# Transformer block with mixed attention branches and product-key expert layers

A Trainium2 kernel in raw Bass, and a series of changes to it. Each change is traced through the code, then its result is given.

The kernel programs each engine's queue by hand: the tensor engine does projections, transposes and scores, the scalar engine does activations and many PSUM copies, and the vector engine does norms, softmax arithmetic and top-16 selection. Most matmul results go through five PSUM banks taken in turn; `open_bank` waits until the bank's previous job is drained, and `bank_filled` and `bank_drained` semaphores pass each job to its reader and back. Weights stream through the four slots of `wring`, where `weights_in` semaphores announce a load and `unit_begun` tells the loader which units have started. After the first block's attention come four phases of expert iterations, and `PLAN` lists the background steps that the engines run between those iterations. Counts on `x_ready`, `rows_normed`, `inv_rms` and similar semaphores order the residual tiles between engines.

## The inputs

The reference program's inputs, by name, type and shape:

~~~text
x: float32 [1, 256, 1024]
p: float32 [1, 1, 256, 256]
norm_mix: float32 [1, 1024]
w_in: float32 [1, 1024, 5888]
qk_norm_na: float32 [1, 2, 64]
na_rel_bias: float32 [1, 8, 15, 31]
qk_norm_dil: float32 [1, 2, 64]
w_branch_na: float32 [1, 512, 1024]
w_branch_dil: float32 [1, 256, 1024]
w_out: float32 [1, 1024, 1024]
norm_ffn: float32 [1, 1024]
peer_w_query: float32 [1, 1024, 2048]
peer_sub_keys: float32 [1, 2, 128, 128]
peer_expert_u: float32 [1, 16384, 1024]
peer_expert_v: float32 [1, 16384, 1024]
norm_ple: float32 [1, 1024]
w_ple_gate: float32 [1, 1024, 1024]
w_ple: float32 [1, 256, 1024]
meta_tokens_2: float32 [16, 1024]
norm1_g_2: float32 [1, 1024]
w_in_2: float32 [1, 1024, 3088]
w_gate_up_2: float32 [1, 16, 256]
b_gate_up_2: float32 [1, 256]
sb_norm_g_2: float32 [1, 512]
gla_norm_g_2: float32 [1, 512]
w_out_2: float32 [1, 1024, 1024]
norm2_g_2: float32 [1, 1024]
w_peer_q_2: float32 [1, 1024, 1024]
sub_keys1_2: float32 [1, 8, 128, 64]
sub_keys2_2: float32 [1, 8, 128, 64]
expert_u_2: float32 [1, 16384, 1024]
expert_v_2: float32 [1, 16384, 1024]
norm_f_g_2: float32 [1024]
~~~

## The kernel

This version passes the check below. Parts that the changes do not touch are left out, as marked.

~~~python
from contextlib import ExitStack
import numpy as np
import concourse.bass as bass
from concourse import mybir
F32 = mybir.dt.float32
U32 = mybir.dt.uint32
ALU = mybir.AluOpType
ACT = mybir.ActivationFunctionType
AX = mybir.AxisListType
P = 128
D = 1024
DC = D // P
TILES = 2
SEQ = TILES * P
EPS = 1e-6
NEG = -1e30
META = 16
HEAD = 64
NA_HEADS = 8
DIL_GROUPS, DIL_SLOTS = 3, 4
DIL_HEADS = DIL_GROUPS * DIL_SLOTS
GRID_W, GRID_ROWS = 64, SEQ // 64
NA_WIN_ROWS, NA_WIN_COLS = 8, 16
ROT_HALF = 8
ROPE_THETA = 500000.0
QK_HEADS = 2 * NA_HEADS + 2 * DIL_HEADS
PAIRS = QK_HEADS // 2
V_COLS = (NA_HEADS + DIL_HEADS) * HEAD
SB_HEADS = 8
GLA_HEADS, GLA_DK, GLA_DV = 4, 64, 128
RANK = 16
GLA_TAU = 16.0
LEVELS = 8
INTER, LAST = LEVELS, LEVELS + 1
PEER_HEADS, KEYS, TOPK = 8, 128, 16
SLOTS = PEER_HEADS * TOPK
EXPERTS = KEYS * KEYS
RING = 8
ITERS = SLOTS // RING
DVE_SLOTS = (3, 7)
PE_SLOTS = tuple(s for s in range(RING) if s not in DVE_SLOTS)
PHASES = 4
PAIR_HEADS = 2
PICKS = PEER_HEADS // PAIR_HEADS
PICK_ITERS = ITERS // PICKS
WSLOTS = 4
UNIT = 2048
BANKS = 5
OUT_BANK = BANKS
N_IN, N_BRANCH, N_OUT, N_Q1 = 23, 3, 4, 8
N_GATES = 8
ATT_UNITS = 4 + DIL_SLOTS
assert TILES * ATT_UNITS == 2 * N_GATES
N_FIRST = N_IN + N_BRANCH + N_OUT + N_Q1
N_TILE = 4 + 1 + 12 + 4 + 4
N_UNITS = N_FIRST + N_TILE
N_LOADS = N_FIRST + TILES * N_TILE
_at = 0
CONST = {}
# ... lines 60 to 64 left out
N_CONST = _at
def constants():
    c = np.zeros((P, N_CONST), np.float32)
    def put(name, a):
        lo, hi = CONST[name]
        c[:a.shape[0], lo:hi] = a.reshape(a.shape[0], hi - lo)
# ... lines 71 to 90 left out
    put("iota", np.tile(np.arange(TOPK, dtype=np.float32), (P, 1)))
# ... lines 92 to 106 left out
def build(nc, a, out):
    ctx = ExitStack()
    with ctx:
        def sb(name, shape, dt=F32):
            return ctx.enter_context(nc.sbuf_tensor(name, [P, *shape], dt))
        sems = {}
        def sem(name):
            if name not in sems:
                sems[name] = ctx.enter_context(nc.semaphore(name))
            return sems[name]
# ... lines 117 to 121 left out
        X = sb("X", [TILES, D])
# ... lines 123 to 150 left out
        def cst(name, rows=P):
            lo, hi = CONST[name]
            return const[0:rows, lo:hi]
# ... lines 154 to 209 left out
        acc = ctx.enter_context(nc.psum_tensor("acc", [P, 2, 512], F32))
        bank = [ctx.enter_context(nc.psum_tensor(f"bank{b}", [P, 512], F32)) for b in range(BANKS + 1)]
# ... lines 212 to 223 left out
        def filled(eng, name):
            b, turn = job[name]
            eng.wait_ge(sem(f"bank_filled{b}"), turn + 1)
            return bank[b]
        def drained(eng, name):
            b, turn = job[name]
            eng.wait_ge(sem(f"bank_drained{b}"), turn + 1)
        def drain_sem(name):
            return sem(f"bank_drained{job[name][0]}"), job[name][1] + 1
        def na_head(u, i):
            return 4 * (u // 2) + u % 2 + 2 * i
        NORMS = ["mix0", "mix1", "meta", "ffn0", "ffn1", "ple0", "n10", "n20", "ple1", "n11", "n21", "f0", "f1"]
        norm_no = {n: i for i, n in enumerate(NORMS)}
        GAIN_COL = {"mix": 0, "meta": 2, "ple": 1, "n1": 2}
        GAIN_ROW = {"ffn": 0, "n2": 1, "f": 2}
        def key_rows(k):
            return META if k == 0 else P
        def stick_tmp(k):
            return silu[0:META, :] if k == 0 else sb_tmp[:, k - 1, :]
        def norm_place(name):
            if name == "meta":
                return None, meta_x[0:META, :], meta_h[0:META, :], slice(0, META), META
            t = int(name[-1])
            return t, X[:, t, :], hn[:, t, :], slice(META + t * P, META + (t + 1) * P), P
        X_STATE = {"ffn0": 1, "ffn1": 2, "ple0": 3, "n10": 4, "n20": 5, "ple1": 6, "n11": 7, "n21": 8,
                   "f0": 9, "f1": 10}
        PHASE_TILE = [0, 1, 0, 1]
        PHASE_OPEN = [1, 3, 6, 9]
        def block2_steps(t):
            ple, n1, n2 = f"ple{t}", f"n1{t}", f"n2{t}"
            return {0: [("norm_rows", ple), ("norm_cols", ple), ("ple_gate", t, 0)],
# ... lines 255 to 267 left out
                    14: [("norm_cols", n2), ("query2", t, 0), ("query2", t, 1)],
                    15: [("pick_keys", 2 + t, 0), ("pick", 2 + t, 0)]}
        PLAN = [{} for _ in range(PHASES)]
        def plan(phase, steps):
            for turn, names in steps.items():
                PLAN[phase].setdefault(turn, []).extend(names)
        plan(0, {g - 1: [("query1", g)] for g in range(1, PICKS)})
        for g in range(1, PICKS):
            plan(0, {2 * g - 1: [("pick_keys", 0, g)], 2 * g: [("pick", 0, g)]})
        for g in range(PICKS):
            plan(0, {2 * g + 7: [("pick_keys", 1, g)], 2 * g + 8: [("pick", 1, g)]})
        plan(1, block2_steps(0))
        for phase in (2, 3):
            for g in range(1, PICKS):
                plan(phase, {3 * g - 2: [("pick_keys", phase, g)], 3 * g - 1: [("pick", phase, g)]})
        plan(2, block2_steps(1))
        plan(3, {6: [("final", 0)]})
        def segments(phase):
            turns_at = sorted(PLAN[phase])
            if turns_at[0]:
                yield [], 0, turns_at[0]
            for k, turn in enumerate(turns_at):
                yield PLAN[phase][turn], turn, turns_at[k + 1] if k + 1 < len(turns_at) else ITERS
        block = ctx.enter_context(nc.Block())
        @block.tensor
        def _(pe):
            units = [0]
            def unit():
                n = units[0]
                units[0] += 1
                pe.wait_ge(sem(f"weights_in{n % WSLOTS}"), 16 * (n // WSLOTS + 1))
                return wring[:, n % WSLOTS, :]
            def begun(ins):
                ins.then_inc(sem("unit_begun"), 1)
            def open_bank(name):
                b = place(name)
                n, turn = job[name]
                if turn:
                    pe.wait_ge(sem(f"bank_drained{n}"), turn)
                return b
            def fill(ins, name):
                ins.then_inc(sem(f"bank_filled{job[name][0]}"), 1)
            def turn_rows(name, src, rows, chunks=DC):
                for half in range(-(-chunks // 4)):
                    b = open_bank((name, half))
                    n = min(4, chunks - 4 * half)
                    for i in range(n):
                        c = 4 * half + i
                        ins = nc.tensor.transpose(b[:, i * rows:(i + 1) * rows], src[:, c * P:(c + 1) * P],
                                                  ident[0:rows, 0:rows])
                    fill(ins, (name, half))
            def norm(name):
                _, _, rows, _, n = norm_place(name)
                pe.wait_ge(sem("rows_normed"), norm_no[name] + 1)
                turn_rows(name, rows, n)
            def to_rows(b, lo, w, cols, n_cols=256, rows=None, first=None):
                m = cols.stop - cols.start
                wv = w.rearrange("p (c n) -> p c n", c=DC)
                for c in range(DC):
                    ins = nc.tensor.matmul(b[0:m, lo:lo + n_cols], hT[:, c, cols], wv[:, c, :],
                                           start=(c == 0), stop=(c == DC - 1))
                    if c == 0 and first:
                        begun(ins)
                return ins
            def to_cols(b, w, cols, first=True, at=0):
                m = cols.stop - cols.start
                wv = w.rearrange("p (c n) -> p c n", c=DC)
                for ct in range(2):
                    for c in range(DC):
                        ins = nc.tensor.matmul(b[:, at + ct * m:at + (ct + 1) * m], wv[:, c, ct * P:(ct + 1) * P],
                                               hT[:, c, cols], start=(c == 0), stop=(c == DC - 1))
                        if first and ct == 0 and c == 0:
                            begun(ins)
                return ins
            tile_cols = [slice(META + t * P, META + (t + 1) * P) for t in range(TILES)]
            both = slice(META, META + SEQ)
            pe.wait_ge(sem("ident_in"), 16)
            norm("mix0")
            norm("mix1")
            norm("meta")
            for t in range(TILES):
                drained(pe, (f"mix{t}", 1))
            def project_in(u):
                w = unit()
                for t in range(TILES):
                    name = ("in", u // 2, t)
                    if u % 2 == 0:
                        open_bank(name)
                    ins = to_rows(bank[job[name][0]], 256 * (u % 2), w, tile_cols[t], first=(t == 0))
                    if u % 2 or u == N_IN - N_GATES - 1:
                        fill(ins, name)
            def project_gate(g, t, w):
                fill(to_rows(open_bank(("gate", g, t)), 0, w, tile_cols[t], first=(t == 0)), ("gate", g, t))
            for u in range(N_IN - N_GATES):
                project_in(u)
            pe.wait_ge(sem("const_in"), 16)
            for t in range(TILES):
                pe.wait_ge(sem("qk_ready"), t + 1)
                turn_rows(("qkT", t), raw[:, t, :], P, PAIRS)
            for t in range(TILES):
                drained(pe, (("qkT", t), 4))
            def scores(n):
                t, u = divmod(n, ATT_UNITS)
                q_cols = slice(t * P, (t + 1) * P)
                for i in range(2 if u < 4 else 3):
# ... lines 373 to 380 left out
                    ins = nc.tensor.matmul(b[:, (i % 2) * SEQ:(i % 2 + 1) * SEQ], qkT[e:e + HEAD, qh // 2, q_cols],
                                           qkT[e:e + HEAD, kh // 2, :], start=True, stop=True)
                    if i == 1 or (u >= 4 and i == 2):
                        fill(ins, ("score", t, u, i // 2))
            def turn_probs(n):
                t, u = divmod(n, ATT_UNITS)
                pe.wait_ge(sem("prob_ready"), n + 1)
                turn_rows(("probT", t, u), prob[n % 2], P, 4 if u < 4 else 6)
            def weigh(n):
                t, u = divmod(n, ATT_UNITS)
                drained(pe, (("probT", t, u), 0 if u < 4 else 1))
                if n == 0:
                    drained(pe, ("in", 7, 1))
                if n == ATT_UNITS:
                    pe.wait_ge(sem("attn_ready"), 1)
# ... lines 396 to 411 left out
            for n in range(TILES * ATT_UNITS):
                turn_probs(n)
                if n % 2 == 0:
                    gate_unit = unit()
                project_gate(n // 2, n % 2, gate_unit)
                if n + 2 < TILES * ATT_UNITS:
# ... lines 418 to 422 left out
            for t in range(TILES):
                drained(pe, (("attnT", t), 1))
            for half in range(2):
                w = unit().rearrange("p (c n) -> p c n", c=4)
                for t in range(TILES):
                    b = open_bank(("na", half, t))
                    for c in range(4):
                        ins = nc.tensor.matmul(b[:, :], hT[:, c, tile_cols[t]], w[:, c, :], start=(c == 0), stop=(c == 3))
                        if c == 0 and t == 0:
                            begun(ins)
                    fill(ins, ("na", half, t))
            w = unit().rearrange("p (c n) -> p c n", c=2)
            for half in range(2):
                for t in range(TILES):
                    b = open_bank(("dil", half, t))
                    for c in range(2):
                        ins = nc.tensor.matmul(b[:, :], hT[:, 4 + c, tile_cols[t]], w[:, c, half * 512:(half + 1) * 512],
                                               start=(c == 0), stop=(c == 1))
                        if c == 0 and t == 0 and half == 0:
                            begun(ins)
                    fill(ins, ("dil", half, t))
            for t in range(TILES):
                pe.wait_ge(sem("merged"), t + 1)
                turn_rows(("mergedT", t), hn[:, t, :], P)
            for t in range(TILES):
                drained(pe, (("mergedT", t), 1))
            out_units = []
            for t in range(TILES):
                for half in range(2):
                    b = open_bank(("out1", half, t))
                    for u in range(2):
                        if t == 0:
                            out_units.append(unit())
                        ins = to_rows(b, 256 * u, out_units[2 * half + u], tile_cols[t], first=(t == (half + u > 0)))
                    fill(ins, ("out1", half, t))
            def query1(g):
                w = [unit() for _ in range(PAIR_HEADS)]
                for t in range(TILES):
                    if g == 0:
                        norm(f"ffn{t}")
                        drained(pe, (f"ffn{t}", 1))
                    b = open_bank(("query1", g, t))
                    for i in range(PAIR_HEADS):
                        ins = to_cols(b, w[i], tile_cols[t], first=(t == (i > 0)), at=2 * P * i)
                    fill(ins, ("query1", g, t))
                    if t == 0 and g == 0:
                        pick_keys(0, 0)
            def key_scores(phase, g):
                t = PHASE_TILE[phase]
                for half in range(2):
                    b = open_bank(("key", phase, g, half))
                    for i in range(PAIR_HEADS):
                        h = PAIR_HEADS * g + i
                        e = HEAD * half
                        if phase < 2:
                            q, k = qpT[:, 2 * h + half, t * P:(t + 1) * P], keys1[:, half, :]
                        else:
                            q, k = query2T[e:e + HEAD, h, :], keys2[e:e + HEAD, h, :]
                        ins = nc.tensor.matmul(b[:, i * P:(i + 1) * P], q, k, start=True, stop=True)
                    fill(ins, ("key", phase, g, half))
            def pick_keys(phase, g):
                if phase < 2:
                    drained(pe, ("query1", g, PHASE_TILE[phase]))
                elif g == 0:
                    drained(pe, ("query2", phase - 2, 1))
                key_scores(phase, g)
            pe.wait_ge(sem("small_in"), SMALL_IN)
            query1(0)
            def norm_cols(name):
                norm(name)
                drained(pe, (name, 1))
            def ple_gate_(t, half):
                name = ("ple_gate", t, half)
                b = open_bank(name)
                for u in range(2):
                    ins = to_rows(b, 256 * u, unit(), tile_cols[t], first=True)
                fill(ins, name)
            def ple_up(t):
                w = unit().rearrange("p (c n) -> p c n", c=2)
                for half in range(2):
                    b = open_bank(("ple", t, half))
                    for c in range(2):
                        ins = nc.tensor.matmul(b[:, :], pT[:, c, t * P:(t + 1) * P], w[:, c, half * 512:(half + 1) * 512],
                                               start=(c == 0), stop=(c == 1))
                        if c == 0 and half == 0:
                            begun(ins)
                    fill(ins, ("ple", t, half))
            def block2_cols(t):
                return slice(0, META + P) if t == 0 else tile_cols[t]
            def sbk_(t):
                for i in range(2):
                    fill(to_cols(open_bank(("sbk", t, i)), unit(), block2_cols(t)), ("sbk", t, i))
            def sbq_(t):
                b = open_bank(("sbq", t))
                for i in range(2):
                    ins = to_cols(b, unit(), tile_cols[t], at=2 * P * i)
                fill(ins, ("sbq", t))
            def low_rank(t):
                kc = block2_cols(t)
                b = open_bank(("lr", t))
                for c in range(DC):
                    ins = nc.tensor.matmul(b[0:RANK, 0:kc.stop - kc.start], w_lr[:, c, :], hT[:, c, kc], start=(c == 0), stop=(c == DC - 1))
                fill(ins, ("lr", t))
            def gla_keys(t):
                fill(to_cols(open_bank(("gk", t)), unit(), block2_cols(t)), ("gk", t))
                fill(to_cols(open_bank(("gq", t)), unit(), tile_cols[t]), ("gq", t))
            def gate_up(t):
                drained(pe, ("lr", t))
                b = open_bank(("z", t))
                ins = nc.tensor.matmul(b[:, 0:256], lrT[0:RANK + 1, META:META + P], w_gu[0:RANK + 1, :], start=True, stop=True)
# ... lines 533 to 537 left out
            def token_rows(name, t, meta):
                b = open_bank((name, t))
                bm = open_bank((name, "meta")) if meta else None
                for i in range(2):
                    w = unit()
                    ins = to_rows(b, 256 * i, w, tile_cols[t], first=True)
                    if i == 1:
# ... lines 545 to 549 left out
            def sbv_(t):
                token_rows("sbv", t, t == 0)
            def gv_(t):
                token_rows("gv", t, t == 0)
            def gr(t):
                token_rows("gr", t, False)
            def key_blocks(t):
                out = [(slice(0, META), 0, META)]
                return out + [(tile_cols[k], 1 + k, P) for k in range(t + 1)]
            def stick_scores(t, hg):
                if hg == 0:
                    drained(pe, ("sbq", t))
                    drained(pe, ("sbk", t, 1))
                e = HEAD * hg
                for k, (cols, _, n) in enumerate(key_blocks(t)):
# ... lines 565 to 584 left out
            def stick_out(t, hg):
                kbs = key_blocks(t)
                out_bank = open_bank(("stick_o", t)) if hg == 0 else bank[OUT_BANK]
                drained(pe, ("sbv", t))
                if t == 0:
                    drained(pe, ("sbv", "meta"))
                for k in range(len(kbs)):
                    drained(pe, ("stick_w", t, hg, k))
                for i in range(4):
                    h = 2 * i + hg
# ... lines 595 to 602 left out
            def gla_start(t):
                if t == 0:
                    drained(pe, ("gv", "meta"))
                    pe.wait_ge(sem("log_decay_meta"), 1)
                    b = open_bank("decay_meta")
# ... lines 608 to 615 left out
                    fill(ins, "klast_meta")
                    drained(pe, "klast_meta")
                    b = open_bank("state_meta")
                    for h in range(GLA_HEADS):
# ... lines 620 to 622 left out
            def gla_decay(t, dt):
                if dt == 0:
                    pe.wait_ge(sem("log_decay"), t + 1)
                    drained(pe, ("gk", t))
                for i in range(3):
                    b = open_bank(("decay", t, dt, i))
# ... lines 629 to 632 left out
            def gla_heads(t, dt):
                out_bank = bank[OUT_BANK]
                if dt == 0:
                    open_bank(("gla_o", t))
                    drained(pe, ("gv", t))
                    drained(pe, "state0" if t else "state_meta")
                pe.wait_ge(sem("gla_qk"), 2 * t + dt + 1)
                if t == 0:
# ... lines 641 to 673 left out
            def mixed_cols(t):
                pe.wait_ge(sem("mixed"), t + 1)
                turn_rows(("mixedT", t), hn[:, t, :], P)
                drained(pe, (("mixedT", t), 1))
            def out2(t, half):
                name = ("out2", half, t)
                b = open_bank(name)
                for u in range(2):
                    ins = to_rows(b, 256 * u, unit(), tile_cols[t], first=True)
                fill(ins, name)
            def query2(t, i):
                b = open_bank(("query2", t, i))
                for k in range(2):
                    ins = to_cols(b, unit(), tile_cols[t], at=2 * P * k)
                fill(ins, ("query2", t, i))
            STEPS = {"query1": query1, "pick_keys": pick_keys, "norm_cols": norm_cols, "ple_gate": ple_gate_, "ple_up": ple_up,
# ... lines 690 to 693 left out
            def background(steps):
                for name, *where in steps:
                    if name in STEPS:
                        STEPS[name](*where)
            for phase in range(PHASES):
                pe.wait_ge(sem("x_ready"), PHASE_OPEN[phase])
                if phase == 0:
                    pe.wait_ge(sem("attn_ready"), 2)
# ... lines 702 to 747 left out
            def load(n, s, at):
                sp.dma_start(wring[:, s, :], a["weights"][at]).then_inc(sem(f"weights_in{s}"), 16)
# ... lines 750 to 768 left out
        def _(act):
            own = [0]
            def mark(ins):
                ins.then_inc(sem("act_step"), 1)
                own[0] += 1
                return own[0]
            def after(n):
                act.wait_ge(sem("act_step"), n)
            def step(ins):
                after(mark(ins))
            def drain(ins, name):
                s, _ = drain_sem(name)
                ins.then_inc(s, 1)
            act.dma_start(const[:, 0:P], a["const"][:, 0:P]).then_inc(sem("ident_in"), 16)
            act.dma_start(gain_col[:, :, :], a["gain_col"]).then_inc(sem("gains_in"), 16)
            act.dma_start(qk_gain, a["qk_gain"].partition_broadcast(P)).then_inc(sem("gains_in"), 16)
            act.dma_start(meta_x[0:META, :], a["meta"]).then_inc(sem("meta_in"), 16)
            def inv_rms(v, width, last=None):
# ... lines 787 to 790 left out
                else:
                    step(ins)
            def norm(name):
                _, x, rows, cols, n = norm_place(name)
                k = norm_no[name]
                if name in X_STATE:
                    act.wait_ge(sem("x_ready"), X_STATE[name])
                elif name == "meta":
                    act.wait_ge(sem("meta_in"), 16)
                else:
                    act.wait_ge(sem("x_in"), 32)
                v = stat[0:n, k:k + 1]
                step(nc.scalar.activation(rows, x, ACT.Square, accum_out=v))
                inv_rms(v, D, "inv_rms")
            def norm_cols(name):
                if name[:-1] in ("ffn", "n2"):
                    turned(name, norm_place(name)[3])
# ... lines 808 to 814 left out
            for name in ("mix0", "mix1", "meta"):
                norm(name)
            act.dma_start(const[:, P:], a["const"][:, P:]).then_inc(sem("const_in"), 16)
            act.dma_start(na_bias, a["na_bias"]).then_inc(sem("masks_in"), 16)
            act.dma_start(dil_mask, a["dil_mask"]).then_inc(sem("masks_in"), 16)
# ... lines 820 to 871 left out
            for t in range(TILES):
                turned(("mergedT", t), tile_cols[t])
            norm("ffn0")
            norm("ffn1")
            def next_gain(row, last):
                act.wait_ge(sem("rows_normed"), norm_no[last] + 1)
                act.dma_start(gain[:, :, :], a["gain"][row:row + 1].partition_broadcast(P)).then_inc(sem("next_gain_in"), 16)
            next_gain(1, "ffn1")
            def query1(g):
                for t in range(TILES):
                    if g == 0:
                        norm_cols(f"ffn{t}")
                    b = filled(act, ("query1", g, t))
                    drain(nc.scalar.copy(qpT[:, 4 * g:4 * g + 4, t * P:(t + 1) * P],
                                         b[:, :].rearrange("p (c t) -> p c t", c=4)), ("query1", g, t))
            def pick(phase, g):
                act.wait_ge(sem("top_shifted"), PICKS * phase + g + 1)
                nc.scalar.activation(tk["exp"], tk["exp"], ACT.Exp).then_inc(sem("top_exp"), 1)
            query1(0)
            pick(0, 0)
            def ple_gate_(t, half):
                b = filled(act, ("ple_gate", t, half))
                drain(nc.scalar.activation(ple_gate[:, half * 512:(half + 1) * 512], b[:, :], ACT.Sigmoid), ("ple_gate", t, half))
            def log_sigmoid(name, rows, dst, signal):
                b = filled(act, name)
                step(nc.scalar.activation(dst, b[0:rows, 0:256], ACT.Abs))
                step(nc.scalar.activation(dst, dst, ACT.Exp, scale=-1.0))
                nc.scalar.activation(dst, dst, ACT.Ln, bias=1.0).then_inc(sem(signal), 1)
            def new_cols(t):
                return (0, META + P) if t == 0 else (META + P, P)
# ... lines 902 to 907 left out
            def sbq_(t):
                b = filled(act, ("sbq", t))
                drain(nc.scalar.mul(sbq, b[:, :].rearrange("p (c t) -> p c t", c=4), HEAD ** -0.5), ("sbq", t))
            def low_rank(t):
                _, n = new_cols(t)
                b = filled(act, ("lr", t))
                act.wait_ge(sem("ones_set"), t + 1)
                drain(nc.scalar.copy(lrT[0:RANK, META + P - n:META + P], b[0:RANK, 0:n]), ("lr", t))
# ... lines 916 to 921 left out
            def gate_up(t):
                log_sigmoid(("z", t), P, lg, "log_gate")
                if t == 0:
                    log_sigmoid("z_meta", META, lg_m[0:META, :], "log_gate_meta")
# ... lines 926 to 931 left out
            def sbv_(t):
                token_rows("sbv", t, sbv[:, 1 + t, :], sbv[0:META, 0, :])
            def gv_(t):
                token_rows("gv", t, gv[:, :], gvm[0:META, :])
            def gr(t):
                b = filled(act, ("gr", t))
                nc.scalar.activation(silu, b[:, :], ACT.Sigmoid).then_inc(sem("gr_sigmoid"), 1)
# ... lines 939 to 978 left out
            def head_norms(t):
                act.wait_ge(sem("mix_squares"), t + 1)
                inv_rms(hstat[:, 0, 0:SB_HEADS], HEAD, "")
                inv_rms(hstat[:, 1, 0:GLA_HEADS], GLA_DV, "mix_inv_rms")
            def mixed_cols(t):
                turned(("mixedT", t), tile_cols[t])
            def query2(t, i):
                b = filled(act, ("query2", t, i))
                drain(nc.scalar.copy(query2T[:, 4 * i:4 * i + 4, :], b[:, :].rearrange("p (c t) -> p c t", c=4)), ("query2", t, i))
            def final(t):
                next_gain(2, "n21")
                norm(f"f{t}")
            STEPS = {"query1": query1, "pick": pick, "norm_rows": norm, "norm_cols": norm_cols, "ple_gate": ple_gate_, "sbk": sbk_,
                     "sbq": sbq_, "low_rank": low_rank, "gla_keys": gla_keys, "gate_up": gate_up, "sbv": sbv_, "gv": gv_, "gr": gr,
                     "stick_scores": stick_scores, "stick_sums": stick_sums, "gla_start": gla_start, "gla_decay": gla_decay,
                     "gla_heads": gla_heads, "mixed_rows": head_norms, "mixed_cols": mixed_cols, "query2": query2, "final": final}
            def background(steps):
                for name, *where in steps:
                    if name in STEPS:
                        STEPS[name](*where)
            for phase in range(PHASES):
                for steps, lo, hi in segments(phase):
                    background(steps)
                    with act.Fori(phase * ITERS + lo, phase * ITERS + hi) as it:
                        for s in range(RING):
                            act.wait_ge(sem("dots"), it * RING + s + 1)
                            nc.scalar.activation(act_dot[:, s:s + 1], dot[:, s:s + 1], ACT.Gelu).then_inc(sem("gelu"), 1)
            norm("f1")
        @block.vector
        def _(dve):
            own = [0]
            def mark(ins):
                ins.then_inc(sem("dve_step"), 1)
                own[0] += 1
                return own[0]
            def after(n):
                dve.wait_ge(sem("dve_step"), n)
            def step(ins):
                after(mark(ins))
            def drain(ins, name):
                s, n = drain_sem(name)
                ins.then_inc(s, 1)
                dve.wait_ge(s, n)
            def norm(name):
                _, x, rows, cols, n = norm_place(name)
                k = norm_no[name]
                dve.wait_ge(sem("inv_rms"), k + 1)
                kind = name if name == "meta" else name[:-1]
                if kind in GAIN_ROW:
                    if kind == "ffn":
                        dve.wait_ge(sem("small_in"), SMALL_IN)
                    else:
                        dve.wait_ge(sem("next_gain_in"), 16 * GAIN_ROW[kind])
                    ins = nc.vector.scalar_tensor_tensor(out=rows, in0=x, scalar=stat[0:n, k:k + 1],
                                                         in1=gain[:, 0, :], op0=ALU.mult, op1=ALU.mult)
                    ins.then_inc(sem("rows_normed"), 1)
                    return
                nc.vector.tensor_scalar(rows, x, stat[0:n, k:k + 1], None, ALU.mult).then_inc(sem("rows_normed"), 1)
            def norm_cols(name):
                _, _, _, cols, n = norm_place(name)
                kind = name if name == "meta" else name[:-1]
                if kind in GAIN_ROW:
                    return
                g = gain_col[:, GAIN_COL[kind], :]
                if kind == "mix":
                    dve.wait_ge(sem("gains_in"), 32)
                for half in range(2):
                    b = filled(dve, (name, half))
                    drain(nc.vector.tensor_tensor(hT[:, 4 * half:4 * half + 4, cols],
                                                  b[:, 0:4 * n].rearrange("p (c t) -> p c t", c=4),
                                                  g[:, 4 * half:4 * half + 4].unsqueeze(2).to_broadcast([P, 4, n]), ALU.mult), (name, half))
            for name in ("mix0", "mix1", "meta"):
                norm(name)
                norm_cols(name)
            dve.wait_ge(sem("ident_in"), 16)
            dve.wait_ge(sem("const_in"), 16)
            dve.wait_ge(sem("masks_in"), 32)
            bias = na_bias.rearrange("p h (j k) -> p (h j) k", k=GRID_W)
            step(nc.vector.tensor_tensor(bias, bias, cst("na_cols").unsqueeze(1).to_broadcast([P, NA_HEADS * 6, GRID_W]), ALU.add))
            for blk in range(5):
                for t in range(TILES):
                    drained(dve, ("in", blk, t))
                    nc.vector.tensor_reduce(hstat[:, t, 8 * blk:8 * blk + 8], sq.rearrange("p (h d) -> p h d", d=HEAD),
                                            AX.X, ALU.add).then_inc(sem("squares_summed"), 1)
            for t in range(TILES):
                dve.wait_ge(sem("qk_inv_rms"), t + 1)
                r = raw[:, t, :].rearrange("p (h d) -> p h d", d=HEAD)
                step(nc.vector.tensor_tensor(r, r, hstat[:, t, :].unsqueeze(2).to_broadcast([P, QK_HEADS, HEAD]), ALU.mult))
                at = 0
                for k, heads in enumerate((NA_HEADS, NA_HEADS, DIL_HEADS, DIL_HEADS)):
                    v = r[:, at:at + heads, :]
                    step(nc.vector.tensor_tensor(v, v, qk_gain[:, k, :].unsqueeze(1).to_broadcast([P, heads, HEAD]), ALU.mult))
                    at += heads
                x1 = r[:, 2 * NA_HEADS:, 0:ROT_HALF]
                x2 = r[:, 2 * NA_HEADS:, ROT_HALF:2 * ROT_HALF]
                rope = cst("rope")[:, t * 2 * ROT_HALF:(t + 1) * 2 * ROT_HALF]
                cos, sin = [rope[:, k * ROT_HALF:(k + 1) * ROT_HALF].unsqueeze(1).to_broadcast([P, 2 * DIL_HEADS, ROT_HALF]) for k in range(2)]
# ... lines 1076 to 1080 left out
            for t in range(TILES):
                for u in range(8):
# ... lines 1083 to 1085 left out
                    p = prob[n % 2]
                    m = amax[:, 2 * (n % 2):2 * (n % 2) + 2]
                    if u < 4:
                        b = filled(dve, ("score", t, u, 0))
# ... lines 1090 to 1105 left out
                step(nc.vector.tensor_tensor(attn[t][:, 0:512].rearrange("p (h d) -> p h d", d=HEAD),
                                             acc[:, 0, :].rearrange("p (h d) -> p h d", d=HEAD),
                                             arec[:, 0:8].unsqueeze(2).to_broadcast([P, 8, HEAD]), ALU.mult))
                ins = nc.vector.tensor_tensor(attn[t][:, 512:768].rearrange("p (h d) -> p h d", d=HEAD),
                                              acc[:, 1, 0:256].rearrange("p (h d) -> p h d", d=HEAD),
                                              arec[:, 8:12].unsqueeze(2).to_broadcast([P, 4, HEAD]), ALU.mult)
                ins.then_inc(sem("attn_ready"), 1)
            for half in range(2):
                c = slice(512 * half, 512 * half + 512)
                for t in range(TILES):
                    b = filled(dve, ("na", half, t))
                    drain(nc.vector.tensor_tensor(hn[:, t, c], sig[:, t, c], b[:, :], ALU.mult), ("na", half, t))
            for half in range(2):
                c = slice(512 * half, 512 * half + 512)
                for t in range(TILES):
                    b = filled(dve, ("dil", half, t))
                    g = sig[:, t, D + 512 * half:D + 512 * half + 512]
                    drain(nc.vector.tensor_tensor(g, g, b[:, :], ALU.mult), ("dil", half, t))
                    ins = nc.vector.tensor_tensor(hn[:, t, c], hn[:, t, c], g, ALU.add)
                    if half:
                        ins.then_inc(sem("merged"), 1)
            for t in range(TILES):
                for half in range(2):
                    c = slice(512 * half, 512 * half + 512)
                    b = filled(dve, ("out1", half, t))
                    drain(nc.vector.tensor_tensor(X[:, t, c], X[:, t, c], b[:, :], ALU.add), ("out1", half, t))
                nc.vector.tensor_copy(amax[:, 12:13], X[:, t, 0:1]).then_inc(sem("x_ready"), 1)
                norm(f"ffn{t}")
            u32 = {n: v.bitcast(U32) for n, v in tk.items()}
            def top16(sources, last_read=None):
                done = [own[0]] * len(sources)
                for k, (src, gone, v, i) in enumerate(sources):
                    done[k] = mark(nc.vector.max(v[:, 0:8], src))
                for k, (src, gone, v, i) in enumerate(sources):
                    after(done[k])
                    mark(nc.vector.max_index(i[:, 0:8], v[:, 0:8], src))
                for k, (src, gone, v, i) in enumerate(sources):
                    ins = nc.vector.match_replace(gone, v[:, 0:8], src, -3.0e38)
                    if last_read and last_read[k]:
                        drain(ins, last_read[k])
                    else:
                        done[k] = mark(ins)
                for k, (src, gone, v, i) in enumerate(sources):
                    after(done[k])
                    done[k] = mark(nc.vector.max(v[:, 8:16], gone))
                for k, (src, gone, v, i) in enumerate(sources):
                    after(done[k])
                    n = mark(nc.vector.max_index(i[:, 8:16], v[:, 8:16], gone))
                after(n)
            def pick_keys(phase, g):
                sources = []
                for half, (v, ix) in enumerate((("v1", "i1"), ("v2", "i2"))):
                    b = filled(dve, ("key", phase, g, half))
                    for i in range(PAIR_HEADS):
                        sources.append((b[:, i * KEYS:(i + 1) * KEYS], keys_gone[:, 2 * half + i, :], tk[v][:, i, :], u32[ix][:, i, :]))
                top16(sources, [None, ("key", phase, g, 0), None, ("key", phase, g, 1)])
            def pick(phase, g):
                t = PHASE_TILE[phase]
                here = slice(PAIR_HEADS * g * TOPK, PAIR_HEADS * (g + 1) * TOPK)
                pairs_of = lambda v: v.rearrange("p (h k) -> p h k", h=PAIR_HEADS)
# ... lines 1166 to 1201 left out
                dve.wait_ge(sem("experts_picked"), PICKS * phase + g + 1)
            pick_keys(0, 0)
            pick(0, 0)
            def ple_up(t):
                for half in range(2):
                    c = slice(512 * half, 512 * half + 512)
                    drained(dve, ("ple_gate", t, half))
                    b = filled(dve, ("ple", t, half))
                    drain(nc.vector.tensor_tensor(ple_gate[:, c], ple_gate[:, c], b[:, :], ALU.mult), ("ple", t, half))
                nc.vector.tensor_tensor(X[:, t, :], X[:, t, :], ple_gate, ALU.add).then_inc(sem("x_ready"), 1)
            def log_sigmoid(name, rows, dst, signal):
                b, _ = job[name]
                z = bank[b]
                drain(nc.vector.scalar_tensor_tensor(out=dst, in0=z[0:rows, 0:256], scalar=0.0, in1=dst, op0=ALU.min, op1=ALU.subtract), name)
                nc.vector.tensor_scalar(dst, dst, 1.0 / GLA_TAU, None, ALU.mult).then_inc(sem(signal), 1)
            def low_rank(t):
                dve.wait_ge(sem("x_ready"), X_STATE[f"n1{t}"])
                nc.vector.memset(lrT[0:32, :], 1.0).then_inc(sem("ones_set"), 1)
            def gate_up(t):
# ... lines 1221 to 1225 left out
            def gr(t):
                dve.wait_ge(sem("gr_sigmoid"), t + 1)
                b, _ = job[("gr", t)]
                drain(nc.vector.tensor_tensor(silu, silu, bank[b][:, :], ALU.mult), ("gr", t))
# ... lines 1230 to 1247 left out
            def stick_out(t, hg):
                if hg:
                    attention_sums("stick_o", t, 0)
            def attention_sums(name, t, half):
                b = filled(dve, (name, t))
                drain(nc.vector.tensor_copy(hn[:, t, 512 * half:512 * half + 512], b[:, :]), (name, t))
            def gla_start(t):
                if t == 0:
                    drained(dve, "decay_meta")
                    nc.vector.tensor_tensor(klm, klm, gkT[:, :, 0:META], ALU.mult).then_inc(sem("key_meta"), 1)
                    b = filled(dve, "state_meta")
# ... lines 1259 to 1265 left out
            def gla_qk(t, dt):
                for i in range(3):
                    drained(dve, ("decay", t, dt, i))
                ev = expd.rearrange("p (l t) -> p l t", t=P)
                if dt:
# ... lines 1271 to 1319 left out
            def out2(t, half):
# ... lines 1321 to 1324 left out
                if half:
                    nc.vector.tensor_copy(amax[:, 12:13], X[:, t, 0:1]).then_inc(sem("x_ready"), 1)
            def final(t):
                norm(f"f{t}")
            STEPS = {"pick_keys": pick_keys, "pick": pick, "norm_rows": norm, "norm_cols": norm_cols, "ple_up": ple_up,
# ... lines 1330 to 1332 left out
            def background(steps):
                for name, *where in steps:
                    if name in STEPS:
                        STEPS[name](*where)
            for phase in range(PHASES):
# ... lines 1338 to 1364 left out
                rows = X[:, t, :].rearrange("p (h d) -> p h d", h=2)
                nc.vector.tensor_tensor(rows, rows, acc[:, :, :], ALU.add).then_inc(sem("x_ready"), 1)
            norm("f1")
SMALL_IN = 16 * 7
STICK_BASE = [0, 4]
def units_of(w, width=256):
    n = w.shape[1]
    return [np.ascontiguousarray(w[:, c:c + width].reshape(w.shape[0] // P, P, width).transpose(1, 0, 2)).reshape(P, -1)
            for c in range(0, n, width)]
# ... lines 1374 to 1413 left out
def kernel(**inputs):
# ... lines 1415 to 1418 left out
    aps = {k[3:]: nc.dram_tensor(k, v.shape, mybir.dt.from_np(v.dtype), kind="ExternalInput").ap() for k, v in arrays.items()}
    out = nc.dram_tensor("out", (SEQ, D), F32, kind="ExternalOutput").ap()
# ... lines 1421 to 1424 left out
~~~

## The check

Each version is built for the chip and then run in the instruction-level simulator with its race detector on. The run must end, and the outputs must be finite and agree with the reference within bounds. A version can fail by a data race (a PSUM bank conflict among them), a semaphore race, a deadlock, NaN or inf, wrong values, a read of memory that it has not written, or a refusal by the build. The simulator fills memory that was never written with NaN and refuses most reads of bytes that still belong to an earlier tile.

## Change 1, to the kernel above

~~~diff
--- before.py
+++ after.py
@@ -341,7 +341,7 @@
                 return ins
             tile_cols = [slice(META + t * P, META + (t + 1) * P) for t in range(TILES)]
             both = slice(META, META + SEQ)
-            pe.wait_ge(sem("ident_in"), 16)
+            pe.wait_ge(sem("const_in"), 16)
             norm("mix0")
             norm("mix1")
             norm("meta")
~~~

The change makes the tensor engine's first wait, ahead of the transposes in `norm("mix0")`, one on `const_in` instead of `ident_in`. Two things are to be checked: whether the scalar engine reaches the DMA that signals `const_in` without needing anything from the tensor engine, and whether the separate DMA into `const[:, 0:P]` is known to have landed before the transposes read `ident`.

Before the `const_in` DMA the scalar engine runs `norm` for "mix0", "mix1" and "meta". Their waits are `x_in` at 32 for the first two and `meta_in` at 16 for the third, then its own `act_step`. The `meta_in` DMA was issued earlier on this same engine, and `x_in` also had to arrive before `rows_normed` could let any transpose start. No norm here waits for `rows_normed`, a bank or `unit_begun`, so the scalar engine reaches the DMA while the tensor engine stands at its first wait.

`const[:, 0:P]` and `const[:, P:]` are two DMAs from the scalar queue, the first issued earlier. Each covers 128 partitions and so uses all 16 SDMA engines. By the Trainium skill, "DMA: Bandwidth & Descriptors", ring entries are consumed in order and each engine's semaphore increment lands only after its earlier writes. `const_in` at 16 therefore holds one increment from every engine that wrote `const[:, 0:P]`, and `ident` is complete before `nc.tensor.transpose` reads it.

Verdict: it passes the check.

Result: the version passed the check.

## Change 2, to the kernel above

~~~diff
--- before.py
+++ after.py
@@ -1047,11 +1047,10 @@
                     drain(nc.vector.tensor_tensor(hT[:, 4 * half:4 * half + 4, cols],
                                                   b[:, 0:4 * n].rearrange("p (c t) -> p c t", c=4),
                                                   g[:, 4 * half:4 * half + 4].unsqueeze(2).to_broadcast([P, 4, n]), ALU.mult), (name, half))
+            dve.wait_ge(sem("const_in"), 16)
             for name in ("mix0", "mix1", "meta"):
                 norm(name)
                 norm_cols(name)
-            dve.wait_ge(sem("ident_in"), 16)
-            dve.wait_ge(sem("const_in"), 16)
             dve.wait_ge(sem("masks_in"), 32)
             bias = na_bias.rearrange("p h (j k) -> p (h j) k", k=GRID_W)
             step(nc.vector.tensor_tensor(bias, bias, cst("na_cols").unsqueeze(1).to_broadcast([P, NA_HEADS * 6, GRID_W]), ALU.add))
~~~

The change moves the vector engine's wait on `const_in` ahead of its first three norms and drops its wait on `ident_in`. Two things are to be checked: whether the scalar engine issues the DMA behind `const_in` without first needing any result of those vector norms, and whether every vector read of `const` stays within columns whose arrival a remaining wait covers.

On the scalar engine three `norm` calls precede the `const_in` DMA. Each waits for `x_in` or `meta_in`, then runs a `Square` activation and `inv_rms`, with waits on its own `act_step`. The vector engine's part of a norm starts with `dve.wait_ge(sem("inv_rms"), k + 1)` and ends by raising `rows_normed`. The dependence runs from scalar to vector only: nothing ahead of the DMA waits for `rows_normed` or for a bank that the vector engine drains. The DMA is issued and the new wait is met; the tensor engine's wait for `rows_normed` then passes as the norms follow.

The vector engine reads `cst("na_cols")` and `cst("rope")`, both after the moved wait. Columns from `P` on are the DMA that signals `const_in`. Columns `0:P` come from the earlier DMA on the same queue. Both span 128 partitions and use 16 SDMA engines, and the Trainium skill, "DMA: Bandwidth & Descriptors", places each engine's increment after its earlier writes. `const_in` at 16 thus covers every column of `const`.

Verdict: it passes the check.

Result: the version passed the check.

## Change 3, to the kernel above

~~~diff
--- before.py
+++ after.py
@@ -465,8 +465,9 @@
                     for i in range(PAIR_HEADS):
                         ins = to_cols(b, w[i], tile_cols[t], first=(t == (i > 0)), at=2 * P * i)
                     fill(ins, ("query1", g, t))
-                    if t == 0 and g == 0:
-                        pick_keys(0, 0)
+                    if t == 0:
+                        drained(pe, ("query1", g, t))
+                        key_scores(0, g)
             def key_scores(phase, g):
                 t = PHASE_TILE[phase]
                 for half in range(2):
@@ -481,11 +482,12 @@
                         ins = nc.tensor.matmul(b[:, i * P:(i + 1) * P], q, k, start=True, stop=True)
                     fill(ins, ("key", phase, g, half))
             def pick_keys(phase, g):
-                if phase < 2:
-                    drained(pe, ("query1", g, PHASE_TILE[phase]))
-                elif g == 0:
+                if phase >= 2 and g == 0:
                     drained(pe, ("query2", phase - 2, 1))
-                key_scores(phase, g)
+                if phase == 1:
+                    drained(pe, ("query1", g, 1))
+                if phase:
+                    key_scores(phase, g)
             pe.wait_ge(sem("small_in"), SMALL_IN)
             query1(0)
             def norm_cols(name):
~~~

The change computes phase 0 key scores for each group inside `query1(g)`, between the two tiles, and leaves the tensor engine's `pick_keys` to the later phases. Two things are to be checked: whether `key_scores(0, g)` reads tile 0 of `qpT` only after its copy, and whether every bank it opens early can be drained by the vector engine's later `pick_keys` without waiting on the stalled tensor engine.

The scalar engine copies tile 0 of group `g` into `qpT` and drains `("query1", g, 0)` with that copy. `drained(pe, ("query1", g, t))` stands ahead of `key_scores(0, g)`, so the scores read finished columns.

Banks are taken in turn, five in all. From group 2's key scores on, the openings run key(0,2,0), key(0,2,1), query1(2,1), query1(3,0), key(0,3,0), key(0,3,1). The last reuses the bank of key(0,2,0), five openings earlier, so at turn 2 `query1(3)` waits in `open_bank` for that bank's drain. Its drainer is the vector engine's `pick_keys(0, 2)`, planned for turn 3.

The scalar engine's turn 2 is `query1(3)`, then `pick(0, 1)`. It waits there for `("query1", 3, 1)`, which the tensor engine fills only after key(0,3,1). Behind that wait sit the `Exp` that raises `top_exp` and iteration 2's `Gelu`. The vector engine's turn 2 is `pick(0, 1)`, whose weights need that `Exp`, so it never reaches turn 3. Tensor waits for vector, vector for scalar, scalar for tensor: the circle is closed.

Verdict: it deadlocks.

Result: the version deadlocked.

~~~text
DeadlockException: Deadlock detected!
simulate(): machine quiescent with 46 timeline(s) still parked — deadlock:
  core 0 I-13006: parked on SemWait { wait: SyncWait { sync_type: semaphore, id: 126, ant_name: Some("slot_free"), wait_mode: sem_ge_reg, wait_value: None, wait_reg: Some("Pool_tmp_4052") }, receive_overhead_ns: 8 }
  core 0 I-13178: parked on SemWait { wait: SyncWait { sync_type: semaphore, id: 111, ant_name: Some("unit_begun"), wait_mode: sem_ge_reg, wait_value: None, wait_reg: Some("SP_tmp_6465") }, receive_overhead_ns: 0 }
  core 0 I-13271: parked on DeviceAcquire { device: Engine { engine: Activation, component: WAIT_STAGE }, role: OTHER, parts: DeviceParts { mask: 65535, mode: 0 } }
[cut]
~~~

## Change 4, to the kernel above

~~~diff
--- before.py
+++ after.py
@@ -446,7 +446,7 @@
                 turn_rows(("mergedT", t), hn[:, t, :], P)
             for t in range(TILES):
                 drained(pe, (("mergedT", t), 1))
-            out_units = []
+            out_units = [unit() for _ in range(N_OUT)]
             for t in range(TILES):
                 for half in range(2):
                     b = open_bank(("out1", half, t))
~~~

The change fills `out_units` with `N_OUT` calls of `unit()` before the `out1` loop, whose own `out_units.append(unit())` stays. Two things are to be checked: whether the loads of all units taken ahead can be issued before any `out1` matmul increments `unit_begun`, and whether the total of `unit()` calls still pairs each later use with its own load in `wring`.

Before `out1` the tensor engine has taken 23 input units and 3 branch units, numbers 0 to 25, and each has raised `unit_begun` once, giving 26. The comprehension asks for units 26 to 29. Unit 29 belongs in slot 29 % 4 = 1 and waits for `weights_in1` at 128. That slot holds unit 25, the `dil` weights. For unit 25 `begun` marks its first matmul, so a count of 26 says of unit 25 only that it has started. Its reads are known to be over when unit 26 begins, at count 27.

The 27th increment comes from the first `out1` matmul, which stands behind the wait for unit 29 on the same queue. The loader waits for `unit_begun`, and the tensor engine waits for the load. No `out1` bank fills, so the vector engine never raises `x_ready` and the scalar norm of `ffn0` waits too.

The pairing is a second fault: the remaining `append` would take units 30 to 33, which are `query1` weights, while indices 0 to 3 use the first four. The queue stops at the fourth call, before any `append`.

Verdict: it deadlocks.

Result: the version deadlocked.

~~~text
DeadlockException: Deadlock detected!
simulate(): machine quiescent with 18 timeline(s) still parked — deadlock:
  core 0 I-13183: parked on SemWait { wait: SyncWait { sync_type: semaphore, id: 111, ant_name: Some("unit_begun"), wait_mode: sem_ge_reg, wait_value: None, wait_reg: Some("SP_tmp_6477") }, receive_overhead_ns: 0 }
  core 0 I-13270: parked on DeviceAcquire { device: Engine { engine: Activation, component: WAIT_STAGE }, role: OTHER, parts: DeviceParts { mask: 65535, mode: 0 } }
  core 0 I-13271: parked on DeviceAcquire { device: Engine { engine: Activation, component: WAIT_STAGE }, role: OTHER, parts: DeviceParts { mask: 65535, mode: 0 } }
  core 0 I-13272: parked on DeviceAcquire { device: Engine { engine: Activation, component: WAIT_STAGE }, role: OTHER, parts: DeviceParts { mask: 65535, mode: 0 } }
[cut]
~~~
